# A change to a kernel

A Trainium2 kernel in raw Bass. Each change is traced through the code before it is run; then its result is given, and at the end why.

## The inputs

From the reference program:

~~~python
D_MODEL = 1024
BATCH = 1
SEQ = 256
DEPTH = 2
GRID_W = 64
CTX_LEN = 256
HEAD_DIM = 64
NORM_EPS = 1e-6
POOL_WIDTH = D_MODEL // 4
POOL_WINDOWS = (2, 4, 8, 16)
POOL_GROUP = POOL_WIDTH // 4
GLA_WIDTH = D_MODEL // 4
GLA_DK = 64
GLA_DV = 64
GLA_HEADS = GLA_WIDTH // GLA_DV
GLA_GATE_RANK = 16
GLA_GATE_NORM = 16.0
GLA_CHUNK = 64
ATTN_WIDTH = D_MODEL // 2
ATTN_Q_HEADS = ATTN_WIDTH // HEAD_DIM
ATTN_KV_HEADS = ATTN_Q_HEADS // 4
ATTN_KV_WIDTH = ATTN_KV_HEADS * HEAD_DIM
Q_BLOCK = 128
ROPE_THETA = 10000.0
MLP_HIDDEN = 4 * D_MODEL
IN_SIZES = (POOL_WIDTH,
            GLA_HEADS * GLA_DK, GLA_HEADS * GLA_DK,
            GLA_WIDTH, GLA_WIDTH,
            GLA_GATE_RANK, GLA_GATE_RANK,
            ATTN_WIDTH, ATTN_KV_WIDTH, ATTN_KV_WIDTH)
IN_WIDTH = sum(IN_SIZES)
MIX_WIDTH = POOL_WIDTH + GLA_WIDTH + ATTN_WIDTH
FOX_HEADS = 4
FOX_HEAD_DIM = 64
MOBA_HEADS = 4
MOBA_HEAD_DIM = 64
MOBA_BLOCK = 256
MOBA_TOPK = 3
MOBA_Q_CHUNK = 32
MLA_HEADS = 8
def setup_inputs(seed=0):
    out = dict(first_inputs(seed))
    for name, value in second_inputs(seed + 1).items():
        if name != "x":
            out[name + "_2"] = value
    return out
def setup_inputs(seed=0):
    import zlib
    import numpy as np
    out = dict(_drawn_inputs(seed))
    spreads = {}
    factors = {'g_mix': 3.351,
     's_pool': 3.046,
     'b_gate': 8.0,
     'g_gla': 8.0,
     'g_q': 8.0,
     'g_k': 8.0,
     'g_q_lat_2': 4.394}
    for name, (base, spread) in spreads.items():
        noise = np.random.default_rng([zlib.crc32(name.encode()), seed]).standard_normal(out[name].shape)
        drawn = base * np.exp(spread * noise) if base else spread * noise
        out[name] = __import__('jax').numpy.asarray(drawn.astype(out[name].dtype))
    for name, factor in factors.items():
        out[name] = (out[name] * factor).astype(out[name].dtype)
    return out
~~~

## The kernel

This version passes the check below. Parts that the changes do not touch are left out, as marked.

~~~python
import math
import numpy as np
import concourse.bass as bass
from concourse import mybir
from contextlib import ExitStack
D = 1024
P = 128
KT = D // P
L = 2
S = 256
TS = S // P
MODC = 512
# ... lines 13 to 16 left out
EPS = 1e-6
# ... lines 18 to 50 left out
    key = MODS[12 * i + 2 * part]
# ... lines 52 to 59 left out
    def take(m):
        got = mods[:m]
        del mods[:m]
        return got
# ... lines 64 to 80 left out
PLACE = {key: i for i, key in enumerate(key for key in LOADS if key[0][:3] != "par")}
def landed():
    at, out = [0] * NSLOT, {}
    for key, i in PLACE.items():
# ... lines 85 to 115 left out
def counter():
    seen = {}
    def nth(sem, k=1):
        seen[sem.name] = seen.get(sem.name, 0) + k
        return seen[sem.name]
    return nth
def trunks(nc, a, out):
# ... lines 123 to 128 left out
    with ctx:
        def sb(name, shape):
            return ctx.enter_context(nc.sbuf_tensor(name, shape, f32))
        def sem(name):
            return ctx.enter_context(nc.semaphore(name))
# ... lines 134 to 137 left out
        actT_r = nc.alloc_sbuf_tensor_at("actT_r", [P, KT, 512], f32r, offset=base)
        ring_r = nc.alloc_sbuf_tensor_at("ring_r", [P, NSLOT, SLOT], f32r, offset=base + 4 * KT * 512)
        arena_r = nc.alloc_sbuf_tensor_at("arena_r", [P, ARENA], f32r, offset=base + 4 * (KT * 512 + NSLOT * SLOT))
        X = sb("X", [P, 4, D])
        params = sb("params", [P, 3972])
        GA = sb("GA", [P, 2, D])
# ... lines 144 to 151 left out
        modT = sb("modT", [P, 2, KT, 2])
# ... lines 153 to 161 left out
        ms = sb("ms", [P, 64])
        rs = sb("rs", [P, 64])
        neghalf = sb("neghalf", [P, 64])
        ss = sb("ss", [P, 48])
# ... lines 166 to 214 left out
        act2_lo, act2_lo_r = actT[:, :, S:2 * S], actT_r[:, :, S:2 * S]
        tmpx = params[:, 0:1024].rearrange("p (a n) -> p a n", a=2)
        y2 = params[:, 0:2048].rearrange("p (t n) -> p t n", t=2)
# ... lines 218 to 248 left out
        junk2 = params[:, 2560:3072]
        bank = [ctx.enter_context(nc.psum_tensor(f"bank{i}", [P, 512], f32)) for i in range(5)]
        twin = ctx.enter_context(nc.psum_tensor("twin", [P, 2, 512], f32))
        last_bank = ctx.enter_context(nc.psum_tensor("bank7", [P, 512], f32))
        VB, AB, SB, MB, GB = bank[0:2], (bank[2], bank[4]), (twin[:, 0, :], twin[:, 1, :]), bank[3], [last_bank]
        names = """cons_in slot_read par_in ga_in m_filled t5_stored t5_in out_stored
            v_filled v_emptied a_filled a_emptied s_filled s_emptied g_filled g_emptied v_step a_step
# ... lines 256 to 262 stand in the diff
         x_in, gf_in, x_ready, sq_ready, xn_ready, zlog_ready, la_ready, exps_in, exps_out, qk_ready,
# ... lines 264 to 270 stand in the diff
        def slot(key):
            return ring[:, PLACE[key] % NSLOT, :]
        def normal(n):
            return xn if n <= 2 * L else y2
        def extent(buf, key):
            kind, l, c = key
            k_, n = KT, MODC
# ... lines 278 to 291 left out
        def after(key):
            i = SPLITS.index(key) + 1
            return [] if i == len(SPLITS) or key[0][:2] == "in" and SPLITS[i][0][:3] == "out" else [SPLITS[i]]
# ... lines 295 to 315 left out
        mark = {}
        handed = []
# ... lines 318 to 325 left out
        def _(sp):
            order = list(PLACE)
            def landed(*key):
                sp.wait_ge(slot_in[PLACE[key] % NSLOT], LANDED[key])
            for key in LOADS:
                kind, l, c = key
                if kind == "par1":
                    if l > 0:
                        sp.wait_ge(x_ready, updates(kind, l))
                    sp.dma_start(params[:, 0:p1n], a["par1"][l]).then_inc(par_in, 16)
                    continue
                if kind == "par2a":
                    sp.wait_ge(slot_read, SPLITS.index(("down1", 1, 0) if l == 0 else ("up2", 0, 0)) + 1)
                    sp.dma_start(small2, a["par2"][l, :, PAR2_BIG:p2n]).then_inc(late_in, 16)
                    continue
                if kind == "par2b":
                    sp.wait_ge(x_ready, updates("par2", l))
# ... lines 343 to 387 left out
            sp.wait_ge(x_ready, updates("par2", L))
            sp.dma_start(out[0].rearrange("(t p) d -> p t d", p=P), X[:, 0:2, :]).then_inc(out_stored, 16)
            sp.wait_ge(out_stored, 16)
        @block.tensor
        def _(pe):
# ... lines 393 to 397 left out
            def take(r):
                banks, filled, emptied = rings[r]
                if k[r] >= len(banks):
                    pe.wait_ge(emptied, k[r] - len(banks) + 1)
                k[r] += 1
                return banks[(k[r] - 1) % len(banks)], filled
# ... lines 404 to 406 left out
            def mm(out_, lhsT, rhs, start=True, stop=True, inc=None):
                ins = nc.tensor.matmul(out_, lhsT, rhs, start=start, stop=stop)
                if inc is not None:
                    ins.then_inc(inc, 1)
# ... lines 411 to 413 left out
            def tr(out_, in_, inc=None):
                n = in_.shape[0]
                ins = nc.tensor.transpose(out_, in_, ident[0:n, 0:n])
                if inc is not None:
                    ins.then_inc(inc, 1)
                elif k["unread"]:
                    ins.then_inc(slot_read, 1)
                    k["unread"] -= 1
# ... lines 422 to 429 left out
                    pe.wait_ge(wp_ready, P_SPLITS.index(key) + 1)
                k["open"] = 1
                return upper(key), lower(key)
            def three(out_, lhs, rhs, first, last, inc=None):
# ... lines 434 to 441 stand in the diff
                        k["turned"] -= 1
                    three(out_, lhs(i), rhs(i), i == order[0], i == order[-1], inc if i == order[-1] else None)
            def contract(out_, lhs, rhs, inc, n=KT):
                for i in range(n):
                    mm(out_, lhs(i), rhs(i), i == 0, i == n - 1, inc if i == n - 1 else None)
# ... lines 447 to 462 left out
            def mod_columns(b):
# ... lines 464 to 466 left out
                for j in range(4):
                    mm(bk[:, 32 * j:32 * j + n], part_sums[:, b % 2, j * P:(j + 1) * P], const("each32")[:, 0:n],
                       inc=filled if j == 3 else None)
            def gate(i, part, vec, half):
# ... lines 471 to 473 left out
                mm(bk[:, :], const("each32")[:, one:one + 1].broadcast_to([P, P]), part_sums[:, b % 2, :], inc=filled)
            def gates_of(i):
                return [(vec, half) for half in range(2) for vec in range(vectors(i))]
            def turn(tiles, width, src):
                for ft in range(KT):
                    b, filled = take("va"[ft % 2])
                    for n, t in enumerate(tiles):
                        tr(b[:, n * P:(n + 1) * P], src(ft, t), filled if n == len(tiles) - 1 else None)
            def normed(tiles, n):
# ... lines 483 to 488 stand in the diff
                if j == jobs_until(l, 1):
                    pe.wait_ge(par_in, nth(par_in, 16))
                    done("v", mark["job", l, j - 1][0])
                    done("a", mark["job", l, j - 1][1])
                    b, filled = take("s")
                    for t in range(4):
                        tr(b[0:32, t * P:(t + 1) * P], u[:, t, RF:RF + 32], filled if t == 3 else None)
# ... lines 496 to 501 left out
            def heads(l):
# ... lines 503 to 510 left out
                for g in range(2):
                    b, filled = take("v")
                    for t in range(4):
                        for e in range(2):
                            mm(b[64 * e:64 * e + 64, t * P:(t + 1) * P], u[:, t, AK + 64 * g:AK + 64 * g + 64],
                               ident, inc=filled if t == 3 and e == 1 else None)
                mark["kT", l] = k["v"]
            def decays(l):
                pe.wait_ge(la_ready, nth(la_ready))
                b, filled = take("a")
                for t in range(4):
                    for j in range(4):
                        mm(b[:, 4 * t + j:4 * t + j + 1], la[:, t, j * P:(j + 1) * P], const("up16")[:, P - 1:P],
                           inc=filled if t == 3 and j == 3 else None)
# ... lines 525 to 575 left out
            def gated_values(l, t):
                done("v", mark["St", l])
                pe.wait_ge(AT_ready, nth(AT_ready))
                for par_ in range(2):
                    po = 64 * par_
                    b, filled = take("v")
                    for hp in range(2):
# ... lines 583 to 586 left out
                        for d in dirs:
                            j = 2 * d + hp
                            last = d == dirs[-1]
# ... lines 590 to 604 left out
            def pooled(l):
                n = S if l == L - 1 else 512
                done("a", mark["mT", l])
                for g in range(2):
                    b, filled = take("v")
                    mm(b[:, 0:n], par1("wpool").rearrange("p (g n) -> p g n", g=2)[:, g, :], mT[:, g, 0:n],
                       inc=filled)
# ... lines 612 to 671 left out
            def layer1(l):
# ... lines 673 to 705 left out
                for q in range(4):
# ... lines 707 to 716 left out
                    for half in range(2):
                        w = weights(("down1", l, 2 * q + half))
                        for t in tiles1(l):
                            b, filled = take("v")
                            for i in range(KT):
                                if t == 0 and half == 0:
                                    pe.wait_ge(hid_ready, nth(hid_ready))
                                three(b[:, :], [hid_hi[:, t, i, :], hid_lo_r[:, t, i, :]],
                                      [x[:, i, :] for x in w], i == 0, i == KT - 1, filled if i == KT - 1 else None)
                    if l == 0:
# ... lines 727 to 734 stand in the diff
                        mark["w2"] = weights(("in2", l, c))
# ... lines 736 to 742 stand in the diff
                def turned_heads(src, tok, rows, hp, r):
                    b, filled = take(r)
                    for e in range(2):
                        for t in range(TS):
                            tr(b[0:rows, S * e + t * P:S * e + (t + 1) * P], src(t, 2 * hp + e),
                               filled if e == 1 and t == 1 else None)
                    mark[tok, l, r, hp] = k[r]
                def scores(j):
# ... lines 751 to 756 left out
                    for e, h in enumerate(hs):
                        if kind == "fox":
                            lhs, rhs = qfT[0:66, h, q * P:(q + 1) * P], kfT[0:66, h, 0:n]
                        elif kind == "moba":
                            lhs, rhs = qmT[:, h, q * P:(q + 1) * P], kmT[:, h, 0:n]
                        else:
                            lhs, rhs = qcT[0:96, h, q * P:(q + 1) * P], kcT[0:96, h, 0:n]
                        mm(b[:, n * e:n * e + n], lhs, rhs, inc=filled if h == hs[-1] else None)
                def weights_turned(j):
                    pe.wait_ge(p2_ready, nth(p2_ready))
# ... lines 767 to 779 left out
                def pair_turned(pr):
                    b, filled = take("v")
                    for i in range(2):
                        ft = 2 * pr + i
# ... lines 784 to 787 left out
                def latents_turned(t, r):
                    b, filled = take(r)
                    for i in range(4):
                        mm(b[:, i * P:(i + 1) * P], mix2[:, t, (4 + i) * P:(5 + i) * P], diag2[:, 4 + t, :],
                           inc=filled if i == 3 else None)
# ... lines 793 to 796 left out
                pe.wait_ge(lf_ready, nth(lf_ready))
# ... lines 798 to 801 left out
                pe.wait_ge(lat_ready, nth(lat_ready))
# ... lines 803 to 814 left out
                pe.wait_ge(qa_ready, nth(qa_ready))
# ... lines 816 to 849 left out
                for j in range(AHEAD, len(STEPS2) + AHEAD):
# ... lines 851 to 856 left out
                    if j == AHEAD:
                        pe.wait_ge(heads_ready, nth(heads_ready))
# ... lines 859 to 871 left out
                        latents_turned(0, "v")
                def mixed(t):
                    return lambda i: [x[i // 4][:, i % 4, t * P:(t + 1) * P] for x in (mix_hi2, mix_lo2)]
                gate(L + l, 2, 0, 0)
# ... lines 876 to 881 stand in the diff
                for i in range(4):
                    three(banks[1][0][:, :], mixed(1)(i), [x[:, i, :] for x in w], i == 0, False)
                pe.wait_ge(mixt_ready, nth(mixt_ready))
                latents_turned(1, "a")
                done("a", mark["mix2", l, 3])
                for i in range(4, KT):
                    three(banks[1][0][:, :], mixed(1)(i), [x[:, i, :] for x in w], False, i == KT - 1,
                          banks[1][1] if i == KT - 1 else None)
                gate(L + l, 2, 0, 1)
                w = weights(("out2", l, 1))
# ... lines 892 to 897 stand in the diff
                    for m in range(2):
                        b, filled = take("s")
                        for g in range(2):
                            linear(b[:, S * g:S * (g + 1)],
                                   lambda i: [x[:, i, S * g + m * P:S * g + (m + 1) * P] for x in w],
# ... lines 903 to 908 stand in the diff
                            for i in range(k0, k1):
                                if t == 0 and half == 0:
                                    pe.wait_ge(hid_ready, nth(hid_ready))
                                three(b[:, :], [x[:, i, t * P:(t + 1) * P] for x in (hid2_hi, hid2_lo_r)],
# ... lines 913 to 931 left out
        def _(dve):
# ... lines 933 to 935 left out
            def step(ins, signal=v_step):
                ins.then_inc(signal, 1)
                dve.wait_ge(signal, nth(signal))
            def filled(r="v"):
                banks, s = {"v": (VB, v_filled), "s": (SB, s_filled), "g": (GB, g_filled)}[r]
                n = nth(s)
                dve.wait_ge(s, n)
                return banks[(n - 1) % len(banks)]
            def emptied(ins, r="v"):
                ins.then_inc(v_emptied if r == "v" else s_emptied, 1)
            def tt(o, x, y, op):
                return v.tensor_tensor(o, x, y, op)
            def minus_abs(x):
                return v.scalar_tensor_tensor(out=x, in0=x, scalar=-1.0, in1=x, op0=ALU.mult, op1=ALU.min)
            def power(ins, at, n):
                ins.then_inc(ms_ready, 1)
                handed.append(("power", at, n))
                dve.wait_ge(rstd_ready, nth(rstd_ready))
# ... lines 954 to 968 left out
            def modulate(i, half):
                m = vectors(i) if i != 1 or half else 2
                gain = gcol[:, (0 if i < L else 2) + half, i % L, :]
                shift, scale = [modc[:, b % 2, at:at + 2, :, 0:m].rearrange("p h j v -> p (h j) v")
# ... lines 973 to 982 left out
            def norm_tile(t, n):
                dve.wait_ge(sq_ready, nth(sq_ready))
                rstd([(t, 1, D)])
                step(v.tensor_scalar(normal(n)[:, t, :], X[:, t, :], rs[:, t:t + 1], None, ALU.mult), xn_ready)
            def split(keys):
                for key in keys:
                    if key in P_SPLITS and ("split", key) not in handed:
                        handed.append(("split", key))
                    if key not in V_SPLITS:
                        continue
                    part = slice(0, min(share(key), lower(key).shape[1]))
# ... lines 994 to 1001 stand in the diff
                ks = slice(4 * part, 4 * part + 4)
                step(tt(lower(key)[:, ks], extent(slot(key), key)[:, ks], upper(key)[:, ks].bitcast(f32), ALU.subtract),
                     w_ready if part else v_step)
            def rest(lo, lo_r, hi, signal):
                step(tt(lo_r, lo, hi.bitcast(f32), ALU.subtract), signal)
            def turned(tiles, lo, lo_r):
                n = P * len(tiles)
                for ft in range(KT):
                    if ft % 2 == 0:
                        b = filled()
                        for s in range(len(tiles) // 2):
                            step(v.tensor_scalar(lo[:, ft, S * s:S * s + S], b[:, S * s:S * s + S],
                                                 modT[:, 1, ft, s:s + 1], modT[:, 0, ft, s:s + 1], ALU.mult, ALU.add),
                                 v_emptied if s == len(tiles) // 2 - 1 else v_step)
                        step(v.tensor_copy(actT_r[:, ft, 0:n], lo[:, ft, 0:n]))
# ... lines 1017 to 1022 stand in the diff
                        b = filled()
                        step(v.tensor_copy(lo[:, ft, 0:n], b[:, 0:n]), v_emptied)
                        step(v.tensor_copy(actT_r[:, ft, 0:n], lo[:, ft, 0:n]))
                        rest(lo[:, ft, 0:n], lo_r[:, ft, 0:n], actT_r[:, ft, 0:n], act_ready)
                    else:
                        handed.append(("rest", lo_r[:, ft, 0:n], lo[:, ft, 0:n], actT_r[:, ft, 0:n]))
# ... lines 1029 to 1042 left out
            def ak_sums():
# ... lines 1044 to 1048 left out
                v.tensor_scalar(ms[:, 0:40], ss[:, 0:40], 1.0 / 64, EPS, ALU.mult, ALU.add).then_inc(ms_ready, 1)
# ... lines 1050 to 1064 left out
            def beside_in1(l, j):
# ... lines 1066 to 1082 left out
                if t in tiles1(l):
                    dve.wait_ge(a_emptied, mark["job", l, j - 1][1])
# ... lines 1085 to 1087 left out
                for t in range(4):
                    if j != k_done + 2 + t:
                        continue
                    if t == 0:
                        dve.wait_ge(rstd_ready, nth(rstd_ready))
# ... lines 1093 to 1103 left out
            def decays(l):
                for t in range(4):
                    dve.wait_ge(a_emptied, mark["dec", l] + 1 + t)
# ... lines 1107 to 1109 left out
            def states(l):
                for n, pair in enumerate(STATES):
                    for d, (t, to) in enumerate(pair):
                        b = filled()
                        for hp in range(2):
                            j = 2 * d + hp
                            o = St[:, to, 64 * j:64 * j + 64]
                            part = b[:, 64 * hp:64 * hp + 64]
                            if n == 0:
                                ins = v.tensor_copy(o, part)
                            else:
                                ins = v.scalar_tensor_tensor(out=o, in0=St[:, t, 64 * j:64 * j + 64],
# ... lines 1122 to 1124 left out
            def differences(l, t):
                dve.wait_ge(a_emptied, mark["bT", l, t])
# ... lines 1127 to 1166 left out
            def gated_sums(l):
# ... lines 1168 to 1172 left out
                v.tensor_scalar(ms[:, 0:4 * n], ss[:, 0:4 * n], 1.0 / 64, EPS, ALU.mult, ALU.add).then_inc(ms_ready, 1)
                handed.append(("power", 0, 4 * n))
            def gated_norm(l):
# ... lines 1176 to 1178 left out
                dve.wait_ge(rstd_ready, nth(rstd_ready))
# ... lines 1180 to 1243 left out
            def layer1(l):
# ... lines 1245 to 1281 left out
                for q in range(4):
# ... lines 1283 to 1303 left out
                    for half in range(2):
                        late = after(("down1", l, 2 * q + half))
                        if l > 0:
                            split(late)
                        behind = None
                        if q == 3 and half == 1:
# ... lines 1310 to 1315 stand in the diff
                step(v.scalar_tensor_tensor(out=X[:, t, :], in0=X[:, t, :], scalar=rs[:, t:t + 1], in1=gf,
                                            op0=ALU.mult, op1=ALU.mult), x_ready)
                norm_tile(t, 2 * L)
# ... lines 1319 to 1355 stand in the diff
                dve.wait_ge(a_emptied, mark["in2", l, 0, 1])
                dve.wait_ge(late_in, 16 * (l + 1))
                step(tt(lft[:, :, :], lat[:, :, FL:LAT], bc(par2("b_forget"), 1, 2), ALU.add))
                step(v.tensor_scalar(lf[:, :, :], lft[:, :, :], 0.0, None, ALU.min))
                step(minus_abs(lft[:, :, :]), fneg_ready)
                for t in range(TS):
                    squares(SP[:, 0, 0:256], lat[:, t, CQ:CKV], t)
                    squares(SP[:, 1, 0:128], lat[:, t, CKV:KR], 2 + t)
                step(v.tensor_scalar(ms[:, 0:2], ss[:, 0:2], 1.0 / 256, EPS, ALU.mult, ALU.add))
                v.tensor_scalar(ms[:, 2:4], ss[:, 2:4], 1.0 / 128, EPS, ALU.mult, ALU.add).then_inc(ms_ready, 1)
                handed.append(("power", 0, 4))
                dve.wait_ge(rstd_ready, nth(rstd_ready))
# ... lines 1368 to 1374 left out
                dve.wait_ge(flog_ready, nth(flog_ready))
# ... lines 1376 to 1410 left out
                def largest(j):
# ... lines 1412 to 1419 left out
                    else:
                        for e, h in enumerate(hs):
                            mask = t5[:, h, :] if kind == "moba" else const("causal")
                            step(v.tensor_tensor_reduce(out=SP[:, j % 2, S * e:S * e + S], in0=b[:, S * e:S * e + S],
                                                        in1=mask, scale=1.0, scalar=-3.0e38, op0=ALU.add, op1=ALU.max,
                                                        accum_out=mx[:, at + e:at + e + 1]),
# ... lines 1426 to 1437 left out
                def group_scales(at, n):
                    dve.wait_ge(rstd_ready, nth(rstd_ready))
# ... lines 1440 to 1442 left out
                def mean_squares(at, n, width):
                    v.tensor_scalar(ms[:, at:at + n], ss[:, at:at + n], 1.0 / width, EPS, ALU.mult, ALU.add)\
                     .then_inc(ms_ready, 1)
# ... lines 1446 to 1451 left out
                def rest_latents(t, b, signal):
                    dve.wait_ge(mixh_ready, nth(mixh_ready))
# ... lines 1454 to 1474 left out
                dve.wait_ge(a_emptied, mark["kv", l])
# ... lines 1476 to 1480 left out
                for j in range(AHEAD, len(STEPS2) + AHEAD):
# ... lines 1482 to 1489 left out
                    if j == 10:
                        dve.wait_ge(gsq_ready, nth(gsq_ready, 4))
# ... lines 1492 to 1494 left out
                    if j == 12:
                        mod_columns(L + l + 1)
                        modulate(L + l, 1)
                        dve.wait_ge(gsq_ready, nth(gsq_ready))
                        mean_squares(4, 1, 512)
                    if j == 13:
                        group_scales(4, 1)
                        for pr in range(2):
                            b = filled()
                            dve.wait_ge(mixh_ready, nth(mixh_ready))
                            for i in range(2):
                                step(rest2(2 * pr + i, slice(0, S), b[:, S * i:S * i + S]),
                                     v_emptied if i == 1 else v_step)
                    if j == 14:
                        rest_latents(0, filled(), v_emptied)
                        nth(v_emptied)
                squares(sq2, mix2[:, 1, 512:1024], 5)
                mean_squares(5, 1, 512)
# ... lines 1513 to 1520 stand in the diff
                    dve.wait_ge(sg_ready, nth(sg_ready))
                    b = filled("s")
                    g = sg2[:, m % 2, :]
                    step(v.scalar_tensor_tensor(out=g, in0=g, scalar=1.0, in1=b[:, 0:S], op0=ALU.add, op1=ALU.mult))
                    step(v.scalar_tensor_tensor(out=hid2_lo[:, m, :], in0=g, scalar=0.5, in1=b[:, S:512],
                                                op0=ALU.mult, op1=ALU.mult), s_emptied)
                    step(v.tensor_copy(hid2_hi[:, m, :], hid2_lo[:, m, :]))
                    rest(hid2_lo[:, m, :], hid2_lo_r[:, m, :], hid2_hi[:, m, :], hid_ready)
# ... lines 1529 to 1535 stand in the diff
            step(v.tensor_copy(t5col, bc(t5tab, 2, P)))
            dve.wait_ge(cexp_ready, 1)
            step(v.tensor_scalar(csig[:, :], csig[:, :], 1.0, None, ALU.add))
            step(v.reciprocal(csig[:, :], csig[:, :]))
# ... lines 1540 to 1554 left out
        def _(act):
            nth = counter()
            at1 = {}
            def step(ins, signal=a_step):
                ins.then_inc(signal, 1)
                act.wait_ge(signal, nth(signal))
            def filled(r="a"):
                banks, s = (AB, a_filled) if r == "a" else (SB, s_filled)
                n = nth(s)
                act.wait_ge(s, n)
                return banks[(n - 1) % len(banks)]
            def f(o, x, func, **kw):
                return nc.scalar.activation(o, x, func, **kw)
            def sums(b):
                act.wait_ge(m_filled, MODS.index(batch(b)[-1]) + 1)
                step(f(part_sums[:, b % 2, :], MB[:, :], ACT.Copy), sums_ready)
            def gate_loads(n):
                i, part = n // 2, n % 2
                bias = a["b_mod"] if i < L else a["b_ada_2"]
                bias = bias[i % L:i % L + 1, 3 * D * part + 2 * D:3 * D * part + 3 * D]
                act.dma_start(GA[:, 0, :], bias.partition_broadcast(P)).then_inc(ga_in, 16)
                if i < L:
                    src = bias
                else:
                    src = a["g_mix_post_2" if part == 0 else "g_ffn_post_2"][i - L:i - L + 1, :]
                act.dma_start(GA[:, 1, :], src.partition_broadcast(P)).then_inc(ga_in, 16)
            def squared(tiles, n):
                for t in tiles:
                    for _ in range(2 if n == 2 * L else 1):
# ... lines 1584 to 1593 stand in the diff
                n = P * len(tiles)
                for ft in range(1, KT, 2):
                    b = filled()
                    for s in range(len(tiles) // 2):
                        last = s == len(tiles) // 2 - 1
                        step(f(lo[:, ft, S * s:S * s + S], b[:, S * s:S * s + S], ACT.Identity,
                               scale=modT[:, 1, ft, s:s + 1], bias=modT[:, 0, ft, s:s + 1]),
                             a_emptied if last else a_step)
                    step(f(actT_r[:, ft, 0:n], lo[:, ft, 0:n], ACT.Copy), acth_ready)
            def split(keys):
                for key in keys:
                    slot_wait(act, key)
                    i = SPLITS.index(key)
                    if i >= 2:
                        act.wait_ge(slot_read, i - 1)
                    if key[0] == "out1" and key[2] == 1:
                        act.wait_ge(w_ready, V_SPLITS.index(SPLITS[i - 1]) + 1)
                    step(f(upper(key), extent(slot(key), key), ACT.Copy), whi_ready)
            def split_part(key, part):
                slot_wait(act, key)
                act.wait_ge(slot_read, SPLITS.index(key) - 1)
                ks = slice(4 * part, 4 * part + 4)
                step(f(upper(key)[:, ks], extent(slot(key), key)[:, ks], ACT.Copy), whi_ready if part else half_ready)
# ... lines 1617 to 1666 left out
            def attend(l):
# ... lines 1668 to 1674 left out
                if i < len(pairs):
                    k0 = pairs[i][2]
                    act.wait_ge(nm_ready, nth(nm_ready))
                    for e in range(2):
                        at = 2 * (i % 4) + e
                        step(f(Pr[:, e, 0:512 - k0], twin[:, e, 0:512 - k0], ACT.Exp, bias=nm[:, e:e + 1],
                               scale=0.125, accum_out=rsum[:, at:at + 1]), s_emptied)
# ... lines 1682 to 1706 left out
            def layer1(l):
# ... lines 1708 to 1729 left out
                act.wait_ge(v_filled, mark["pv1", l])
# ... lines 1731 to 1738 left out
                for q in range(4):
                    for c in (2 * q, 2 * q + 1):
                        split(after(("up1", l, c)))
                        for m in (1, 3):
                            i = 4 * (c % 2) + m
                            b = filled()
                            low = hid_lo[:, tiles, i, :]
                            step(f(low, b[:, 0:n].rearrange("p (t n) -> p t n", n=P), ACT.Relu), a_emptied)
                            step(f(low, low, ACT.Square))
                            step(f(hid_hi[:, tiles, i, :], low, ACT.Copy), hsq_ready)
# ... lines 1749 to 1755 stand in the diff
                split(after(("in2", l, 1)))
                act.wait_ge(fneg_ready, nth(fneg_ready))
                softplus(lft[:, :, :], flog_ready)
                b = filled()
                step(f(qa[:, 4:8, 0:64], b[:, 0:256].rearrange("p (h c) -> p h c", h=4), ACT.Copy, scale=0.125))
                step(f(ka[:, 4:8, 0:64], b[:, 256:512].rearrange("p (h c) -> p h c", h=4), ACT.Copy), a_emptied)
                split(after(("in2", l, 2)))
# ... lines 1763 to 1779 left out
                def high_latents(t, b):
                    for i in range(4):
                        step(f(mix_hi2[1][:, i, t * P:(t + 1) * P], b[:, i * P:(i + 1) * P], ACT.Copy,
                               scale=ggcol[:, l, 4 + i:5 + i]), mixh_ready if i == 3 else a_step)
# ... lines 1784 to 1802 left out
                for j in range(AHEAD, len(STEPS2) + AHEAD):
# ... lines 1804 to 1812 left out
                    if j == 9:
                        act.wait_ge(v_emptied, mark["pv2", l, 5])
# ... lines 1815 to 1818 left out
                    if j == 11:
                        act.wait_ge(v_emptied, mark["pv2", l, 7])
                        step(f(sq2a, mix2[:, 0, 512:1024], ACT.Square, accum_out=ss[:, 4:5]), gsq_ready)
                        sums(L + l + 1)
                    if j == 13:
                        for pr in range(2):
                            n = mark["mix2", l, pr]
                            act.wait_ge(v_filled, n)
                            for i in range(2):
                                step(f(mix_hi2[0][:, 2 * pr + i, :], VB[(n - 1) % 2][:, S * i:S * i + S], ACT.Copy,
                                       scale=ggcol[:, l, 2 * pr + i:2 * pr + i + 1]), mixh_ready if i else a_step)
                    if j == 14:
                        n = mark["mix2", l, 2]
                        act.wait_ge(v_filled, n)
# ... lines 1833 to 1839 stand in the diff
                for m in range(F2 // P):
                    if m % 2 == 0:
                        split(after(("up2", l, m // 2)))
                    b = filled("s")
# ... lines 1844 to 1849 stand in the diff
            act.dma_start(t5hot, a["t5hot"]).then_inc(cons_in, 16)
            act.dma_start(X[:, 0:2, :], a["x"][0].rearrange("(t p) d -> p t d", p=P)).then_inc(x_in, 16)
            act.dma_start(X[:, 2:4, :], a["ctx"][0].rearrange("(t p) d -> p t d", p=P)).then_inc(x_in, 16)
            act.wait_ge(cons_in, 16 * NCONS)
            step(f(csig[:, :], cols[:, 0:24], ACT.Exp, scale=-1.0), cexp_ready)
# ... lines 1855 to 1861 left out
        def _(pool):
# ... lines 1863 to 1866 left out
            for kind, *what in handed:
                if kind == "power":
                    at, n = what
                    pool.wait_ge(ms_ready, nth(ms_ready))
                    nc.gpsimd.tensor_tensor(rs[:, at:at + n], ms[:, at:at + n], neghalf[:, at:at + n], ALU.pow)\
                      .then_inc(rstd_ready, 1)
                elif kind == "t5":
                    pool.wait_ge(v_emptied, 4)
# ... lines 1875 to 1884 left out
                else:
                    key = what[0]
                    pool.wait_ge(whi_ready, SPLITS.index(key) + 1)
                    part = slice(share(key), KT)
                    nc.gpsimd.tensor_tensor(lower(key)[:, part], extent(slot(key), key)[:, part],
                                            upper(key)[:, part].bitcast(f32), ALU.subtract).then_inc(wp_ready, 1)
# ... lines 1891 to 1985 left out
~~~

## The check

Each version is built for the chip and then run in the instruction-level simulator with its race detector on. The run must end, and the outputs must be finite and agree with the reference within bounds. A version can fail by a data race, a semaphore race, a deadlock, NaN or inf, wrong values, a read of memory that it has not written, or a refusal by the build. The simulator fills memory that was never written with NaN and refuses most reads of bytes that still belong to an earlier tile.

## Change 1, to the kernel above

~~~diff
--- before.py
+++ after.py
@@ -256,7 +256,7 @@
             gla_ready ms_ready rstd_ready pool_ready cexp_ready cT_ready sums_ready modT_ready
             x_in gf_in x_ready sq_ready xn_ready zlog_ready la_ready exps_in exps_out qk_ready
             ke_ready AT_ready gexp_ready aq_ready nm_ready mixt_ready hid_ready hsq_ready whi_ready w_ready wp_ready acth_ready act_ready actp_ready
-            fneg_ready flog_ready lf_ready qa_ready lat_ready heads_ready p2_ready sg_ready mixh_ready late_in half_ready gsq_ready""".split()
+            fneg_ready flog_ready lf_ready qa_ready lat_ready heads_ready p2_ready sg_ready mixh_ready late_in half_ready gsq_ready high_ready""".split()
         (cons_in, slot_read, par_in, ga_in, m_filled, t5_stored, t5_in, out_stored,
          v_filled, v_emptied, a_filled, a_emptied, s_filled, s_emptied, g_filled, g_emptied, v_step, a_step,
          gla_ready, ms_ready, rstd_ready, pool_ready, cexp_ready, cT_ready, sums_ready, modT_ready,
@@ -264,7 +264,7 @@
          ke_ready, AT_ready, gexp_ready, aq_ready, nm_ready, mixt_ready, hid_ready, hsq_ready,
          whi_ready, w_ready, wp_ready, acth_ready, act_ready, actp_ready,
          fneg_ready, flog_ready, lf_ready, qa_ready, lat_ready, heads_ready,
-         p2_ready, sg_ready, mixh_ready, late_in, half_ready, gsq_ready) = [sem(n) for n in names]
+         p2_ready, sg_ready, mixh_ready, late_in, half_ready, gsq_ready, high_ready) = [sem(n) for n in names]
         slot_in = [sem(f"slot_in{i}") for i in range(NSLOT)]
         p1at, p1n = offsets(PAR1)
         p2at, p2n = offsets(PAR2)
@@ -434,8 +434,12 @@
                 mm(out_, lhs[0], rhs[0], first, False)
                 mm(out_, lhs[0], rhs[1], False, False)
                 mm(out_, lhs[1], rhs[0], False, last, inc)
-            def linear(out_, lhs, rhs, inc, order=range(KT)):
+            def linear(out_, lhs, rhs, inc, order=range(KT), turned=False, between=None):
                 for i in order:
+                    if between and i == 4:
+                        between()
+                    if turned and i in (0, 4):
+                        pe.wait_ge(act_ready, nth(act_ready))
                     if k["turned"]:
                         who = actp_ready if i % 2 else act_ready
                         pe.wait_ge(who, nth(who))
@@ -483,6 +487,13 @@
                 pe.wait_ge(xn_ready, nth(xn_ready, len(tiles)))
                 turn(tiles, 512, lambda ft, t: normal(n)[:, t, ft * P:(ft + 1) * P])
                 k["turned"] = KT
+            def turn2(t, n):
+                pe.wait_ge(xn_ready, nth(xn_ready))
+                for g, r in enumerate("va"):
+                    b, filled = take(r)
+                    for i in range(4):
+                        ft = 4 * g + i
+                        tr(b[:, i * P:(i + 1) * P], normal(n)[:, t, ft * P:(ft + 1) * P], filled if i == 3 else None)
             def done(r, n):
                 pe.wait_ge(rings[r][2], n)
             def beside_in1(l, j):
@@ -727,8 +738,8 @@
                         fill()
                 through()
             def layer2(l):
+                turn2(0, 2 * (L + l))
                 fill()
-                normed([0, 1], 2 * (L + l))
                 def project(c, t):
                     c0, c1 = CH2[c]
                     if t == 0:
@@ -736,7 +747,8 @@
                     w = mark["w2"]
                     b, filled = take("va"[t])
                     linear(b[:, 0:c1 - c0], lambda i: [x[:, i, t * P:(t + 1) * P] for x in (actT_r, act2_lo_r)],
-                           lambda i: [x[:, i, :] for x in w], filled)
+                           lambda i: [x[:, i, :] for x in w], filled, turned=c == 0,
+                           between=(lambda: turn2(1, 2 * (L + l))) if c + t == 0 else None)
                     mark["in2", l, c, t] = k["va"[t]]
                     if t == TS - 1:
                         through()
@@ -876,6 +888,7 @@
                 done("v", mark["mix2", l, 2])
                 w = weights(("out2", l, 0))
                 banks = [take("v") for t in range(TS)]
+                mark["y", l, 0] = k["v"]
                 for i in range(KT):
                     three(banks[0][0][:, :], mixed(0)(i), [x[:, i, :] for x in w], i == 0, i == KT - 1,
                           banks[0][1] if i == KT - 1 else None)
@@ -892,6 +905,7 @@
                 for t in range(TS):
                     b, filled = take("v")
                     linear(b[:, :], mixed(t), lambda i: [x[:, i, :] for x in w], filled)
+                mark["y", l, 1] = k["v"]
                 normed([0, 1], 2 * (L + l) + 1)
                 for c in range(F2 // 256):
                     w = weights(("up2", l, c))
@@ -903,6 +917,7 @@
                                    lambda i: [x[:, i, 0:S] for x in (actT_r, act2_lo_r)], filled if g == 1 else None)
                 for half in range(2):
                     banks = [take("v") for t in range(TS)]
+                    mark["y", l, 2 + half] = k["v"]
                     for c, (k0, k1) in enumerate(HC2):
                         w = weights(("down2", l, 3 * half + c))
                         for t, (b, filled) in enumerate(banks):
@@ -994,8 +1009,8 @@
                     dve.wait_ge(whi_ready, SPLITS.index(key) + 1)
                     step(tt(lower(key)[:, part], extent(slot(key), key)[:, part], upper(key)[:, part].bitcast(f32),
                             ALU.subtract), w_ready)
-            def split_part(key, part):
-                if part:
+            def split_part(key, part, parted=True):
+                if part or not parted:
                     dve.wait_ge(whi_ready, SPLITS.index(key) + 1)
                 else:
                     dve.wait_ge(half_ready, nth(half_ready))
@@ -1017,6 +1032,16 @@
                         rest(lo[:, ft, 0:n], lo_r[:, ft, 0:n], actT_r[:, ft, 0:n], act_ready)
                     else:
                         handed.append(("rest", lo_r[:, ft, 0:n], lo[:, ft, 0:n], actT_r[:, ft, 0:n]))
+            def turned2(t):
+                c = slice(t * P, (t + 1) * P)
+                b = filled()
+                for ft in range(4):
+                    step(v.tensor_scalar(act2_lo[:, ft, c], b[:, ft * P:(ft + 1) * P], modT[:, 1, ft, 0:1],
+                                         modT[:, 0, ft, 0:1], ALU.mult, ALU.add), v_emptied if ft == 3 else v_step)
+                step(v.tensor_copy(actT_r[:, 0:4, c], act2_lo[:, 0:4, c]))
+                rest(act2_lo[:, 0:4, c], act2_lo_r[:, 0:4, c], actT_r[:, 0:4, c], act_ready)
+                dve.wait_ge(high_ready, nth(high_ready))
+                rest(act2_lo[:, 4:8, c], act2_lo_r[:, 4:8, c], actT_r[:, 4:8, c], act_ready)
             def turned_mix(fts, n, lo, lo_r):
                 for i, ft in enumerate(fts):
                     if i % 2 == 0:
@@ -1310,6 +1335,8 @@
                             behind = (lambda t: norm_tile(t, 2 * l + 2)) if l < L - 1 else last_norm
                         residual1(tiles1(l), half, gates, behind, late if l == 0 else None)
             def last_norm(t):
+                if t == 1:
+                    turned2(0)
                 dve.wait_ge(sq_ready, nth(sq_ready))
                 rstd([(t, 1, D)])
                 dve.wait_ge(gf_in, 16)
@@ -1319,37 +1346,57 @@
             def squares(o, src, at):
                 step(v.tensor_tensor_reduce(out=o, in0=src, in1=src, scale=1.0, scalar=0.0, op0=ALU.mult,
                                             op1=ALU.add, accum_out=ss[:, at:at + 1]))
-            def residual2(keys, behind):
+            def residual2(keys, late, n):
                 dve.wait_ge(ga_in, nth(ga_in, 32))
+                def scaled(t, half):
+                    c = slice(half * MODC, (half + 1) * MODC)
+                    b = filled()
+                    mean = ms[:, t:t + 1]
+                    dve.wait_ge(gsq_ready, nth(gsq_ready))
+                    if half == 0:
+                        step(v.tensor_scalar(mean, ss[:, t:t + 1], 1.0 / D, EPS, ALU.mult, ALU.add))
+                    else:
+                        v.scalar_tensor_tensor(out=mean, in0=ss[:, 2 + t:3 + t], scalar=1.0 / D, in1=mean,
+                                               op0=ALU.mult, op1=ALU.add).then_inc(ms_ready, 1)
+                        handed.append(("power", t, 1))
+                    step(tt(y2[:, t, c], b[:, :], GA[:, 0, c], ALU.mult), v_emptied)
+                def added(t):
+                    dve.wait_ge(rstd_ready, nth(rstd_ready))
+                    step(v.scalar_tensor_tensor(out=X[:, t, :], in0=y2[:, t, :], scalar=rs[:, t:t + 1],
+                                                in1=X[:, t, :], op0=ALU.mult, op1=ALU.add), x_ready)
                 for half in range(2):
                     c = slice(half * MODC, (half + 1) * MODC)
                     for key in keys[half]:
-                        split(after(key))
+                        if key != keys[1][-1] or n % 2:
+                            split(after(key))
                         if key == keys[half][0]:
                             gate(0, half)
                             step(tt(GA[:, 0, c], GA[:, 0, c], post[:, c], ALU.mult))
+                    if half and n % 2 == 0:
+                        scaled(0, 1)
+                        added(0)
+                        if n:
+                            norm_tile(0, n)
+                        scaled(1, 1)
+                        added(1)
+                        if n:
+                            split_part(late, 0, False)
+                            turned2(0)
+                            norm_tile(1, n)
+                            split_part(late, 1, False)
+                            turned2(1)
+                        continue
                     for t in range(TS):
-                        b = filled()
-                        y = y2[:, t, c]
-                        step(v.tensor_copy(y, b[:, :]), v_emptied)
-                        squares(junk2, y, t)
-                        mean = ms[:, t:t + 1]
-                        if half == 0:
-                            step(v.tensor_scalar(mean, ss[:, t:t + 1], 1.0 / D, EPS, ALU.mult, ALU.add))
-                            step(tt(y, y, GA[:, 0, c], ALU.mult))
-                        else:
-                            v.scalar_tensor_tensor(out=mean, in0=ss[:, t:t + 1], scalar=1.0 / D, in1=mean,
-                                                   op0=ALU.mult, op1=ALU.add).then_inc(ms_ready, 1)
-                            handed.append(("power", t, 1))
-                            step(tt(y, y, GA[:, 0, c], ALU.mult))
-                for t in range(TS):
-                    dve.wait_ge(rstd_ready, nth(rstd_ready))
-                    step(v.scalar_tensor_tensor(out=X[:, t, :], in0=y2[:, t, :], scalar=rs[:, t:t + 1],
-                                                in1=X[:, t, :], op0=ALU.mult, op1=ALU.add), x_ready)
-                for t in range(TS):
-                    behind(t)
+                        scaled(t, half)
+                if n % 2 == 1:
+                    for t in range(TS):
+                        added(t)
+                    for t in range(TS):
+                        norm_tile(t, n)
+                    turned([0, 1], act2_lo, act2_lo_r)
             def layer2(l):
-                turned([0, 1], act2_lo, act2_lo_r)
+                if l == 0:
+                    turned2(1)
                 split(after(("in2", l, 0)))
                 b = filled()
                 step(v.tensor_copy(lat[:, 0, :], b[:, 0:LAT]), v_emptied)
@@ -1513,8 +1560,7 @@
                 group_scales(5, 1)
                 dve.wait_ge(a_filled, mark["mix2", l, 3])
                 rest_latents(1, AB[(mark["mix2", l, 3] - 1) % 2], a_emptied)
-                residual2([[("out2", l, 0)], [("out2", l, 1)]], lambda t: norm_tile(t, 2 * (L + l) + 1))
-                turned([0, 1], act2_lo, act2_lo_r)
+                residual2([[("out2", l, 0)], [("out2", l, 1)]], None, 2 * (L + l) + 1)
                 for m in range(F2 // P):
                     if m % 2 == 0:
                         split(after(("up2", l, m // 2)))
@@ -1529,7 +1575,7 @@
                     if m == 1 and l < L - 1:
                         modulate(L + l + 1, 0)
                 residual2([[("down2", l, 3 * half + c) for c in range(3)] for half in range(2)],
-                          lambda t: norm_tile(t, 2 * (L + l) + 2) if l < L - 1 else None)
+                          ("in2", l + 1, 0) if l < L - 1 else None, 2 * (L + l) + 2 if l < L - 1 else 0)
             step(v.memset(ss[:, :], 0.0))
             step(v.memset(cpad[:, :, :, :], 0.0))
             dve.wait_ge(cons_in, 16 * NCONS)
@@ -1584,10 +1630,22 @@
                         if n:
                             act.wait_ge(x_ready, nth(x_ready))
                         step(f(normal(n)[:, t, :], X[:, t, :], ACT.Square, accum_out=ss[:, t:t + 1]), sq_ready)
-                if n not in (0, 2):
+                if n not in (0, 2) and tiles[-1] in (1, 3):
                     gate_loads(n)
-            def normed(tiles, n):
-                if n:
+            def squares2(l, stage, half, t):
+                n = mark["y", l, 2 * stage + half] - 2
+                act.wait_ge(v_filled, n + t + 1)
+                step(f(junk2, VB[(n + t) % 2][:, :], ACT.Square, accum_out=ss[:, 2 * half + t:2 * half + t + 1]),
+                     gsq_ready)
+            def turned2(t):
+                c = slice(t * P, (t + 1) * P)
+                b = filled()
+                for i in range(4):
+                    step(f(act2_lo[:, 4 + i, c], b[:, i * P:(i + 1) * P], ACT.Identity, scale=modT[:, 1, 4 + i, 0:1],
+                           bias=modT[:, 0, 4 + i, 0:1]), a_emptied if i == 3 else a_step)
+                step(f(actT_r[:, 4:8, c], act2_lo[:, 4:8, c], ACT.Copy), high_ready)
+            def normed(tiles, n, squares=True):
+                if n and squares:
                     squared(tiles, n)
                 act.wait_ge(modT_ready, nth(modT_ready))
                 lo = act_lo if n < 2 * L else act2_lo
@@ -1749,7 +1807,17 @@
                     for half in range(2):
                         split(after(("down1", l, 2 * q + half)))
             def layer2(l):
-                normed([0, 1], 2 * (L + l))
+                n = 2 * (L + l)
+                if l == 0:
+                    squared([0], n)
+                    squared([1], n)
+                    act.wait_ge(modT_ready, nth(modT_ready))
+                    turned2(0)
+                else:
+                    act.wait_ge(modT_ready, nth(modT_ready))
+                    turned2(0)
+                    squared([1], n)
+                turned2(1)
                 split(after(("in2", l, 0)))
                 b = filled()
                 step(f(lat[:, 1, :], b[:, 0:LAT], ACT.Copy), a_emptied)
@@ -1833,7 +1901,11 @@
                         high_latents(0, VB[(n - 1) % 2])
                 split(after(("out2", l, 0)))
                 high_latents(1, filled())
+                for t in range(TS):
+                    squares2(l, 0, 0, t)
                 split(after(("out2", l, 1)))
+                for t in range(TS):
+                    squares2(l, 0, 1, t)
                 nth(s_filled, len(STEPS2))
                 nth(a_emptied)
                 normed([0, 1], 2 * (L + l) + 1)
@@ -1844,6 +1916,11 @@
                     step(f(sg2[:, m % 2, :], b[:, 0:S], ACT.Tanh, scale=0.5), sg_ready)
                 for c in range(2 * len(HC2)):
                     split(after(("down2", l, c)))
+                    if c % 3 == 2:
+                        squares2(l, 1, c // 3, 0)
+                        if c == 5 and l < L - 1:
+                            squared([0], 2 * (L + l) + 2)
+                        squares2(l, 1, c // 3, 1)
             act.dma_start(cons[:, :], a["cons"]).then_inc(cons_in, 16)
             act.dma_start(cols[:, :], a["cols"]).then_inc(cons_in, 16)
             act.dma_start(t5tab, a["t5_table_2"]).then_inc(cons_in, 16)
~~~

### Trace

1. The hunks in order.
   - Names: a new semaphore `high_ready`, in both the string and the tuple.
   - PE `linear`: gains `turned` and `between`; waits `act_ready` at i = 0 and 4.
   - PE `turn2(t, n)`: waits one `xn_ready`, then puts four transposes in one "v" bank and four in one "a" bank.
   - PE `layer2`: `turn2(0, ..)` replaces `normed`; `turn2(1, ..)` runs between i = 3 and 4 of the first in2 product.
   - PE marks `mark["y", l, 0..3]`, taken from `k["v"]`.
   - DVE `split_part`: gains `parted`. DVE `turned2(t)`: new, touching `act2_lo`, `actT_r`, `act2_lo_r`, `act_ready` and `high_ready`.
   - DVE `last_norm`: calls `turned2(0)` first when t == 1.
   - DVE `residual2`: rewritten with `scaled` and `added`; squares come from ACT through `gsq_ready`, in `ss` columns 0 to 3.
   - DVE `layer2`: `turned2(1)` for l == 0 only.
   - ACT: a `gate_loads` condition, `squares2`, `turned2`, a `squares` flag on `normed`, a new start of `layer2`, and calls to `squares2` around out2 and down2.

2. Semaphore names. The string ends `gsq_ready high_ready` and the tuple ends `gsq_ready, high_ready)`. The order agrees, so the unpacking stays aligned. One more semaphore stays within the 256 on the core that the Trainium skill's overview gives, of which some are reserved. Closed.

3. `squares2` bank arithmetic. `mark["y", l, 0] = k["v"]` follows two takes, so `n = mark - 2` is the count before them. Tile t is fill n + t + 1 and lies in `VB[(n + t) % 2]`, which is what PE's `banks[(k[r] - 1) % len(banks)]` gives. For n = 10: tile 0 is fill 11 in bank 0, tile 1 is fill 12 in bank 1. The indices agree.

4. Can ACT's square and DVE's scaling read the same PSUM bank at once? The Trainium skill's PSUM page says that two engines reading one bank and quadrant together collide. `scaled` has `dve.wait_ge(gsq_ready, nth(gsq_ready))` before `tt(y2[:, t, c], b[:, :], ...)`, and the increment sits on the ACT read itself. ACT emits t = 0, 1 per half and DVE consumes in that order, in both stages. Closed by that wait.

5. Columns of `ss`. `squares2` writes 2*half + t: columns 0, 1, then 2, 3. In stage 1, `squared([0], 6)` rewrites `ss[:, 0:1]` between columns 2 and 3, but only after `x_ready` from `added(0)`, which follows `scaled(0, 0)`, the reader of column 0. Safe.

6. DVE against ACT at the end of down2 for l = 0 (n = 6).
   - DVE: `scaled(0,1)`, `added(0)`, `norm_tile(0)`, `scaled(1,1)`, `added(1)`, `split_part(late, 0, False)`, `turned2(0)`, `norm_tile(1)`, `split_part(late, 1, False)`, `turned2(1)`.
   - ACT: `squares2(.., 0)`, `squared([0], 6)`, `squares2(.., 1)`, then in `layer2(1)` the `modT_ready` wait, `turned2(0)`, `squared([1], 6)`, `turned2(1)`.
   - DVE `turned2(0)` waits for `high_ready`, and ACT gives it before it needs the square of tile 1. `added(1)` has already raised `x_ready` for that square. This boundary has no cycle. Whether `("in2", 1, 0)` has a share in `P_SPLITS`, which `split_part` would not hand to Pool, is decided by left-out lines.

7. The same question at the other entry, from layer1 to layer2 with l = 0. There n = 2 * (L + l) = 4 = 2 * L, so `squared` runs `for _ in range(2 if n == 2 * L else 1)`, two trips per tile. Each trip is `act.wait_ge(x_ready, nth(x_ready))`, then a square that increments `sq_ready`. The first trip squares X after the last residual, the second after the `gf` scaling.

8. DVE at that entry. `behind` is `last_norm` when l = L - 1 and q == 3, half == 1.
   - `last_norm(0)`: wait `sq_ready`, `rstd`, scale X[:, 0] with `x_ready`, then `norm_tile(0, 4)`: wait `sq_ready`, raise `xn_ready`.
   - `last_norm(1)`: `if t == 1: turned2(0)`; only after it the wait on `sq_ready`, `rstd`, and the scaling of X[:, 1] with `x_ready`.

   `turned2(0)` takes `filled()`, writes the low half, then executes `dve.wait_ge(high_ready, nth(high_ready))`, value 1 on this first call.

9. Can PE supply the banks? `turn2(0, 4)` needs one `xn_ready`, given by `norm_tile(0, 4)`, and it precedes `fill()`. No failure is shown here; DVE and ACT can each be given a bank of transposes.

10. ACT at that entry, with l == 0:
   - `squared([0], n)`: two trips, met by the residual of tile 0 and by `last_norm(0)`.
   - `squared([1], n)`: first trip met by the residual of tile 1; second trip waits for the `x_ready` of `last_norm(1)`.
   - only afterwards `act.wait_ge(modT_ready, ...)` and `turned2(0)`, whose last instruction is the first increment of `high_ready`.

   So ACT's second trip on tile 1 waits for an `x_ready` that DVE raises after `turned2(0)`. DVE stands inside `turned2(0)` waiting for a `high_ready` that ACT raises after that second trip.

11. Could the second trip be met by an earlier, surplus `x_ready`? The residual lines are left out, but this square must read X[:, 1] after the `gf` scaling: `norm_tile(1, 4)` derives its rstd from it, and that wait is the printed guard. DVE raises `x_ready` in program order, so a value that covers the scaling cannot be reached before it. The change adds no `x_ready` increment before `last_norm(1)`. Another source of `high_ready`? The name is new and its only increment is `step(f(actT_r[:, 4:8, c], ...), high_ready)` in ACT's `turned2`. Both escapes close.

12. Could engine reordering break the cycle? The Trainium skill's PSUM page says that the ScalarE and VectorE queues are strict FIFO. ACT cannot reach `turned2(0)` ahead of `squared([1], 4)`, and DVE cannot reach the `gf` step ahead of its wait. The cycle stands on every schedule.

13. Remaining places. In `linear`, `act_ready` is waited for at i = 0 and 4 per tile, against two `rest(..., act_ready)` per `turned2`; the counts match. `between` runs before the i = 4 wait, so it does not need tile 1 early. For `n % 2 == 1`, `residual2` keeps both `added` calls ahead of both `norm_tile` calls and then `turned`, and ACT's `normed` still squares both tiles first; no cycle there. In the second model the `gate_loads` condition fires once per stage, on the call that ends in tile 1.

14. Weighing. The cycle of steps 7 to 12 is met first, at the entry of the second model's first layer, and no timing avoids it. DVE waits on `high_ready` >= 1, ACT on the last `x_ready`, and PE then starves. The `split_part` share question lies later and rests on unseen lines. The forecast is a deadlock.

Verdict before the run: it deadlocks (chance of passing: 4 in 100).

### Result

The version deadlocked.

~~~text
DeadlockException: Deadlock detected!
simulate(): machine quiescent with 20 timeline(s) still parked — deadlock:
  core 0 I-13126: parked on SemWait { wait: SyncWait { sync_type: semaphore, id: 162, ant_name: Some("high_ready"), wait_mode: sem_ge_imm, wait_value: Some(1), wait_reg: None }, receive_overhead_ns: 7 }
  core 0 I-15880: parked on SemWait { wait: SyncWait { sync_type: semaphore, id: 128, ant_name: Some("x_ready"), wait_mode: sem_ge_imm, wait_value: Some(14), wait_reg: None }, receive_overhead_ns: 8 }
  core 0 I-16899: parked on SemWait { wait: SyncWait { sync_type: semaphore, id: 119, ant_name: Some("ms_ready"), wait_mode: sem_ge_imm, wait_value: Some(21), wait_reg: None }, receive_overhead_ns: 35 }
[cut]
~~~

## Trying a fix

Step 10 names the cycle: VectorE is parked on `high_ready` 1, ScalarE on `x_ready` 14, Pool on the later `ms_ready` 21; the rest is cut. Behind it, `turn2(1)` takes its "v" bank after the in2 product but fills it first, so VectorE would read the product's bank.

~~~diff
--- before.py
+++ after.py
@@ -488,8 +488,8 @@
                 turn(tiles, 512, lambda ft, t: normal(n)[:, t, ft * P:(ft + 1) * P])
                 k["turned"] = KT
-            def turn2(t, n):
+            def turn2(t, n, held=None):
                 pe.wait_ge(xn_ready, nth(xn_ready))
                 for g, r in enumerate("va"):
-                    b, filled = take(r)
+                    b, filled = held[g] if held else take(r)
                     for i in range(4):
                         ft = 4 * g + i
@@ -746,8 +746,9 @@
                         mark["w2"] = weights(("in2", l, c))
                     w = mark["w2"]
+                    held = [take(r) for r in "va"] if c + t == 0 else None
                     b, filled = take("va"[t])
                     linear(b[:, 0:c1 - c0], lambda i: [x[:, i, t * P:(t + 1) * P] for x in (actT_r, act2_lo_r)],
                            lambda i: [x[:, i, :] for x in w], filled, turned=c == 0,
-                           between=(lambda: turn2(1, 2 * (L + l))) if c + t == 0 else None)
+                           between=(lambda: turn2(1, 2 * (L + l), held)) if c + t == 0 else None)
                     mark["in2", l, c, t] = k["va"[t]]
                     if t == TS - 1:
@@ -1811,11 +1812,7 @@
                 if l == 0:
                     squared([0], n)
-                    squared([1], n)
-                    act.wait_ge(modT_ready, nth(modT_ready))
-                    turned2(0)
-                else:
-                    act.wait_ge(modT_ready, nth(modT_ready))
-                    turned2(0)
-                    squared([1], n)
+                act.wait_ge(modT_ready, nth(modT_ready))
+                turned2(0)
+                squared([1], n)
                 turned2(1)
                 split(after(("in2", l, 0)))
~~~

ScalarE now gives `high_ready` before it asks for the scaled tile 1, so VectorE can reach `last_norm(1)`. Reserving the banks of `turn2(1)` before the product's bank makes take order equal fill order, and both takes need only earlier empties. The remaining risks rest on left-out lines: where `modT_ready` is raised, whether `gf` shares bytes with the activations, and whether `("in2", 1, 0)` has a Pool share. They keep the chance moderate. Chance of passing: 72 in 100.

The patched version passed the check.

The run confirms that both orders hold in the simulator; the patched version was not run on a chip. The patch cures the fault. It gives up squaring tile 1's residual ahead of ScalarE's `turned2(0)`. The bank hunks had no run of their own, so their need is not proven by one. The forecast's "VectorE can reach `last_norm(1)`" is false: `turned2(0)` is called inside it, and what VectorE now reaches is its `sq_ready` wait. The risks named there were guesses at left-out lines.

## Why change 1 failed

The deciding rule, strict FIFO on ScalarE and VectorE, comes from the Trainium skill's PSUM page: neither engine can pass its own wait. Before the change VectorE turned the tiles only after both `last_norm` calls, and ScalarE's `normed` squared both tiles before turning, so no such cycle could form.

The second fault, which the failing run did not reach, has its own rule: VectorE picks a bank by fill count, so fills must come in take order. Before the change the transposes were all issued before the first in2 product took its bank.

The printed waits form the same cycle on a chip, which would hang.

The trace in hindsight. The forecast of a deadlock was right. Step 10 decided it by setting ScalarE's second trip on tile 1 against VectorE's `turned2(0)`. Step 13 was incomplete: it cleared `between` on `act_ready` counts without comparing the order of takes with the order of fills, and so missed the bank mix-up. Its clause that `between` does not need tile 1 early holds for the `act_ready` wait only: `turn2(1, ..)` itself starts with a wait on tile 1's `xn_ready`. Step 6 left the `split_part` share open; the patch does not touch those lines, and the patched version ran through that call and passed. Step 11 did not see the residual lines and argued from printed guards; the message bears it out.

To carry over. When a helper that waits on another engine is moved ahead of a signal, list both engines' waits in program order at each entry, special trip counts included. When a bank is taken inside an open product, compare take order with fill order.
